# A change to a kernel

A Trainium2 kernel in raw Bass. Each change is traced through the code before it is run; then its result is given, and at the end why.

## The inputs

From the reference program:

~~~python
D_MODEL = 2048
BATCH = 1
SEQ = 256
DEPTH = 1
CHUNK = 64
MLSTM_HEADS = 8
MLSTM_WIDTH = D_MODEL
MLSTM_HEAD_DIM = MLSTM_WIDTH // MLSTM_HEADS
QK_CONV_WIDTH = 4
POOL_GROUPS = 4
POOL_WIDTH = D_MODEL // 2
POOL_GROUP_DIM = POOL_WIDTH // POOL_GROUPS
POOL_WINDOWS = (2, 4, 8, 16)
RMS_EPS = 1e-6
IN_SPLITS = (MLSTM_WIDTH, MLSTM_WIDTH, MLSTM_WIDTH, MLSTM_WIDTH, MLSTM_WIDTH,
             MLSTM_HEADS, MLSTM_HEADS, POOL_WIDTH, POOL_WIDTH, D_MODEL, D_MODEL)
IN_WIDTH = 5 * MLSTM_WIDTH + 2 * MLSTM_HEADS + 2 * POOL_WIDTH + 2 * D_MODEL
N_META = 16
D_MIX = D_MODEL
Q_BLOCK = 128
ROPE_THETA = 10000.0
A_HEADS = 8
A_QK_DIM = 64
A_V_DIM = 2 * A_QK_DIM
A_WIDTH = A_HEADS * A_V_DIM
B_HEADS = 8
B_Q_LORA = 512
B_KV_LORA = 256
B_NOPE = 128
B_ROPE = 64
B_V_DIM = 128
B_WIDTH = B_HEADS * B_V_DIM
A_Q_COLS = A_HEADS * 2 * A_QK_DIM
A_K_COLS = A_HEADS * 2 * A_QK_DIM
A_V_COLS = A_WIDTH
A_G_COLS = A_WIDTH
B_CQ_COLS = B_Q_LORA
B_CKV_COLS = B_KV_LORA
def setup_inputs(seed=0):
    out = dict(first_inputs(seed))
    for name, value in second_inputs(seed + 1).items():
        if name != "x":
            out[name + "_2"] = value
    return out
def setup_inputs(seed=0):
    import zlib
    import numpy as np
    out = dict(_drawn_inputs(seed))
    spreads = {}
    factors = {'mlstm_i_bias': 64.0,
     'qk_conv_b': 8.0,
     'mlstm_norm_w': 2.725,
     'attn_norm_w_2': 6.274,
     'diff_lambda_2': 2.871,
     'diff_subln_w_2': 32.357,
     'mla_q_norm_w_2': 8.0,
     'mla_kv_norm_w_2': 8.0,
     'final_norm_w_2': 8.195}
    for name, (base, spread) in spreads.items():
        noise = np.random.default_rng([zlib.crc32(name.encode()), seed]).standard_normal(out[name].shape)
        drawn = base * np.exp(spread * noise) if base else spread * noise
        out[name] = jnp.asarray(drawn.astype(out[name].dtype))
    for name, factor in factors.items():
        out[name] = (out[name] * factor).astype(out[name].dtype)
    return out
~~~

## The kernel

This version passes the check below. Parts that the changes do not touch are left out, as marked.

~~~python
import math
import numpy as np
import concourse.bass as bass
from concourse import mybir
F32 = mybir.dt.float32
F32R = mybir.dt.float32r
ACT = mybir.ActivationFunctionType
ALU = mybir.AluOpType
AX = mybir.AxisListType
P = 128
D = 2048
S = 256
META = 16
L2 = S + META
KC = D // P
TOK = S // P
H = 8
HD = D // H
VW = HD + 1
EPS = 1e-6
LAM0 = 0.8 - 0.6 * math.exp(-0.3 * 0)
MLA_SCALE = (128 + 64) ** -0.5
COLS = 512
SLOT_KC = 2
SLOT = SLOT_KC * COLS
RING = 4
LEAD = 3
# ... lines 28 to 67 left out
LAYOUTS = slot_layouts()
# ... lines 69 to 81 left out
SMALL, SMALL_W = packed((
# ... lines 83 to 86 left out
CONST, CONST_W = packed((
    ("ones", 128), ("dmask", 384), ("inv", 64), ("rel", KEYS),
    ("slope", 8), ("cos", L2), ("sin", L2), ("rot", 128)))
def build_program(nc, ctx, x, meta, w_stream, w_gates, pool_w, small_in, const_in, post_w, final_w, out):
    x1_dram = nc.dram_tensor("x1_kept", (P, TOK, D), F32, kind="Internal").ap()
    BASE = 16512
    R_X, R_C, R_Y, R_Z, R_V, R_T = 51200, 86016, 118784, 151552, 167936, 184384
    KB4 = 4096
    def sb(name, shape, dt, offset):
        return nc.alloc_sbuf_tensor_at(name, shape, dt, offset=BASE + offset)
# ... lines 97 to 102 left out
    xh = sb("xh", [P, KC, S], F32R, R_X)
    xl = sb("xl", [P, KC, S], F32R, R_X + 16384)
# ... lines 105 to 129 left out
    work = [sb(f"work{b}", [P, 4, S], F32, R_T + b * 4352) for b in range(4)]
# ... lines 131 to 135 left out
    cqn = sb("cqn", [P, TOK, COLS], F32, R_T)
    sqs = sb("sqs", [P, COLS], F32, R_T + 4352)
    sqk = sb("sqk", [P, 2, L2], F32, R_T + 4352)
    diagk = sb("diagk", [P, L2], F32, R_T + 2 * 4352)
    stat = sb("stat", [P, 144], F32, T4)
    x2h = sb("x2h", [P, KC, L2], F32R, R_X)
    x2l = sb("x2l", [P, KC, L2], F32R, R_X + 17408)
    metan = sb("metan", [META, D], F32, R_V)
    metasq = sb("metasq", [META, D], F32, R_T)
    metat = sb("metat", [P, KC, META], F32, R_V + 8192)
    aq = sb("aq", [P, H, S], F32, R_C)
    ak = sb("ak", [P, H, L2], F32, R_C + 8192)
    kn = sb("kn", [P, H, L2], F32, R_C + 16896)
# ... lines 149 to 154 left out
    qn = sb("qn", [P, H, S], F32, R_Y + 24576)
    ckvf = sb("ckvf", [P, 3, L2], F32, R_Z)
    avt = sb("avt", [P, H, L2], F32, R_Z + 4608)
    gates = sb("gates", [P, KC, S], F32, R_Z)
# ... lines 159 to 174 left out
    yn = sb("yn", [P, TOK, D], F32, R_C)
    finalw = sb("finalw", [P, D], F32, R_C + 16384)
    x1r = sb("x1r", [P, TOK, D], F32, R_Y)
    ps = nc.alloc_psum_tensor("ps", [P, 8, 512], F32)
    def sm(name, a=0, n=None):
        lo, hi = SMALL[name]
        return small[:, lo + a:lo + a + (n or hi - lo - a)]
    def cn(name, a=0, n=None, p=P):
# ... lines 183 to 192 stand in the diff
        if name not in sems:
            sems[name] = ctx.enter_context(nc.semaphore(name))
        return sems[name]
    raw_in = [sem(f"raw_in{r}") for r in range(RING)]
    wh_done = sem("wh_done")
    split_done = sem("split_done")
    slots_done = sem("slots_done")
    s_tile = sem("first_tile_summed")
    psum_free = [sem("psum_free0"), sem("psum_free1")]
# ... lines 202 to 210 left out
    FIRST_G = group_numbers()
    def pe_group(pe, n, frees, out_at, moving, tiles, tokens, ring=0, kcs=KC, cols=COLS, before=None,
                 chunk=lambda kc: kc, first_tile_early=False, like=None):
        hi, lo = moving
# ... lines 215 to 217 left out
        for k, turn_of in steps:
# ... lines 219 to 230 left out
            for c in range(SLOT_KC):
# ... lines 232 to 241 left out
                else:
                    two = tokens.stop - tokens.start <= S
                    for j in range(cols // P):
                        f = slice(j * P, (j + 1) * P)
                        st = a and (j % 2 == 0 or not two)
                        free(c, j)
                        pe.matmul(out_at(j), whr[:, c, f], hi[:, kc, tokens], start=st, stop=False,
                                  skip_group_check=True)
                        pe.matmul(out_at(j), whr[:, c, f], lo[:, kc, tokens], start=False, stop=False,
                                  skip_group_check=True)
                        last = pe.matmul(out_at(j), wlr[:, c, f], hi[:, kc, tokens], start=False, stop=z,
                                         skip_group_check=True)
            if not tiles or turn_of[-1] == len(tiles) - 1:
# ... lines 255 to 260 stand in the diff
        return lambda m: ps[:, first + m, 0:width]
    def banks(parity):
        return ps[:, 2 * parity:2 * parity + 2, :].rearrange("p b (j s) -> p (b j) s", j=2)
    s_x, s_small, s_const, s_wg = [sem("x_in0"), sem("x_in1")], sem("small_in"), sem("const_in"), sem("wg_in")
    s_x_squares, s_x_mean, s_rstd, s_x_normed = sem("x_squares"), sem("x_mean"), sem("x_rstd"), sem("x_normed")
    s_x_turned, s_x_high, s_x_low = sem("x_turned"), sem("x_high"), sem("x_low")
# ... lines 267 to 278 left out
    s_ga, s_gb, s_merged = sem("ga_sigmoid"), sem("gb_sigmoid"), sem("merged")
    s_out_squares, s_post, s_x_again = sem("out_squares"), sem("post_w_in"), sem("x_again")
    s_out_mean, s_out_rstd, s_x1 = sem("out_mean"), sem("out_rstd"), sem("x1_done")
    s_out = sem("stored")
# ... lines 283 to 291 stand in the diff
    s_cqs, s_cqm, s_cqr, s_cqn, s_cqt, s_cql = (sem("cq_squares"), sem("cq_mean"), sem("cq_rstd"),
                                                sem("cq_normed"), sem("cq_turned"), sem("cq_low"))
    s_avt, s_avm, s_avn = sem("av_kept"), sem("av_turned"), sem("av_done")
    s_qpr, s_qpm, s_qp, s_l1, s_l2, s_lam = (sem("qp_raw"), sem("qp_rotated"), sem("qp_done"), sem("lambda_sums"), sem("lambda_exp"),
                                                   sem("lambda_done"))
    s_gsum, s_gs, s_gate = sem("gate_summed"), sem("gate_sigmoid"), sem("gate_done")
    pair = {name: sem("pair_" + name) for name in (
        "queries", "scores_d", "scores_m", "max_d", "exp_d", "mix", "max_m", "exp_m", "turned_d", "kept_d",
        "sums_d", "squares", "mean", "rstd", "scale", "normed_d", "back_d", "out_d", "turned_m", "kept_m",
# ... lines 301 to 307 left out
    def _(sp):
# ... lines 309 to 315 left out
        with sp.Fori(1, SLOTS // RING) as i:
            for r in range(RING):
                sp.wait_ge(split_done, i * RING + (r - RING + 1))
                sp.dma_start(raw[r][:, :, :], w_stream[bass.ds(i * RING + r, 1), :, :, :].rearrange(
                    "o p c n -> p (o c) n")).then_inc(raw_in[r], 16)
        for n in range(SLOTS - SLOTS % RING, SLOTS):
            sp.wait_ge(split_done, n - RING + 1)
            sp.dma_start(raw[n % RING][:, :, :], w_stream[n]).then_inc(raw_in[n % RING], 16)
# ... lines 324 to 328 left out
        sp.wait_ge(s_xkept, 16)
        sp.wait_ge(s_out, 4 * 16)
    @block.tensor
# ... lines 332 to 343 stand in the diff
        by_feature(xn, s_x_normed, s_x_turned, [(m, b) for m in range(TOK) for b in range(3)])
        def groups(name, i, moving, token_kinds=(), before=None):
            kinds = dict((a, b) for a, b, _ in STAGES)[name]
# ... lines 347 to 350 left out
            for j, kind in enumerate(kinds):
                by_token = kind in token_kinds
                pe_group(pe, FIRST[name] + i * per + off,
                         [(psum_free[j % 2], FIRST_G[name] // 2 + i * (len(kinds) // 2) + j // 2, 0)],
                         whole_bank(2 * (j % 2)) if by_token else half_bank(j % 2), moving[kind],
                         [slice(m * P, (m + 1) * P) for m in range(TOK)] if by_token else None, slice(0, S),
                         kcs=slots_of(kind) * SLOT_KC, like=FIRST[name] + one * per + off,
                         first_tile_early=name == "WO" and not in_loop and (i, j) == (1, 1), before=before and (lambda k, j=j, kind=kind: before(j, kind, k)))
                off += slots_of(kind)
# ... lines 360 to 367 stand in the diff
        pe.wait_ge(s_wgl, 1)
        for kc in range(KC):
            o = ps[0:GATE_W, 4, 0:S]
            pe.matmul(o, wgh[:, kc, :], xh[:, kc, :], start=kc == 0, stop=False)
            pe.matmul(o, wgl[:, kc, :], xh[:, kc, :], start=False, stop=False)
            last = pe.matmul(o, wgh[:, kc, :], xl[:, kc, :], start=False, stop=kc == KC - 1)
# ... lines 374 to 432 left out
        def merged_there(i, j, k):
            pe.wait_ge(s_merged, (k * SLOT_KC + SLOT_KC - 1) // 4 + 1)
            if i == 1 and j == 0 and k == 2:
                pe.wait_ge(s_meta_normed, 1)
                for c in range(KC):
                    last = turn(ps[:, 6, c * META:(c + 1) * META], metan[:, c * P:(c + 1) * P], META)
# ... lines 439 to 442 left out
        uses = [FIRST_G["CKQ"] // 2, FIRST_G["CKQ"] // 2]
        X2 = (x2h, x2l)
# ... lines 445 to 457 stand in the diff
            for parity in parities:
                uses[parity] += 1
        n = FIRST["CKQ"]
        pe_group(pe, n, [(psum_free[0], uses[0], 0)], whole_bank(0), X2, xtok, None, before=x2_there)
        used(0)
        pe_group(pe, n + GROUP, [(psum_free[1], uses[1], 0)], whole_bank(2, L2), X2, None, slice(0, L2), cols=384)
        used(1)
        def second(stage, j, k):
# ... lines 466 to 472 left out
            if stage == "AK" and j == 0 and k == 7:
                pe.wait_ge(s_ckd, 1)
                pe.matmul(ps[:, 6, 0:L2], cn("ones"), diagk[:, :], start=True, stop=True).then_inc(s_ckb, 1)
            if stage == "AV" and j == 0 and k == 2:
                pe.wait_ge(s_ckl, 1)
                pe.matmul(ps[:, 7, 0:L2], cn("rot"), ckvf[:, 2, :], start=True, stop=True).then_inc(s_krm, 1)
# ... lines 479 to 484 left out
            if stage == "AQ" and k == 3:
                pe.wait_ge(s_avt, j + 1)
# ... lines 487 to 646 left out
    def _(act):
        def drain():
            act.drain()
        def split(n, r, layout):
            act.wait_ge(raw_in[r], 16 * slot_turn(n, r) + 16)
            wait(act, slots_done, n - RING + 1)
            act.activation(slot_view(wh_at[r], layout), raw[r][:, :, :], ACT.Copy).then_inc(wh_done, 1)
        act.sem_inc(s_head_kept, 1)
        for m in range(TOK):
            act.wait_ge(s_x[m], 16)
# ... lines 657 to 674 stand in the diff
            act.wait_ge(s_y_summed, 2 * q + m + 1)
            act.activation(sqs[:, :], yn[:, m, q * COLS:(q + 1) * COLS], ACT.Square,
                           accum_out=stat[:, 12 + 4 * m + q:13 + 4 * m + q])
            act.drain().then_inc(s_y_squares, 1)
        def evac(kind, k, i, j, done):
            if kind == "qk":
                q = i * 2 + j
                if k == 0:
                    act.wait_ge(slots_done, done)
                    wait(act, s_qk, q)
                    for jj in range(4):
                        last = act.activation(
                            work[0][:, jj, :], banks(j)[:, jj, :], ACT.Identity,
                            bias=small[:, bass.ds(SMALL["conv_b"][0] + q * 4 + jj, 1)],
                            scale=small[:, bass.ds(SMALL["conv_w"][0] + q * 16 + 4 * jj + 3, 1)])
                    last.then_inc(s_conv_first, 1)
                if k == 3:
                    act.wait_ge(s_conv, q + 1)
                    act.activation(work[1][:, :, :], work[0][:, :, :], ACT.Sigmoid).then_inc(s_conv_sigmoid, 1)
            if kind == "v" and k == 0:
                act.wait_ge(slots_done, done)
# ... lines 696 to 700 left out
                last.then_inc(psum_free[j], 1)
            if kind == "o" and k == 0:
                act.wait_ge(slots_done, done)
# ... lines 704 to 706 left out
                act.activation(work[0][:, :, :], banks(0), ACT.Sigmoid).then_inc(psum_free[0], 1)
            if kind == "z" and k == 0:
                act.wait_ge(slots_done, done)
                act.activation(work[1][:, :, :], banks(1), ACT.Sigmoid).then_inc(s_z_sigmoid, 1)
            if kind == "u" and k == 0:
                act.wait_ge(slots_done, done)
                wait(act, s_pool, i)
                act.wait_ge(s_pad, 1)
                act.activation(upad[:, :, META:META + S], banks(0), ACT.Copy).then_inc(s_u_kept, 1)
                act.drain().then_inc(psum_free[0], 1)
            if kind == "zb" and k == 0:
                act.wait_ge(slots_done, done)
                act.wait_ge(s_y, 4)
                wait(act, s_yb_done, i)
                act.activation(work[1][:, :, :], banks(1), ACT.Sigmoid).then_inc(s_zb_sigmoid, 1)
            if kind == "ga" and k == 0:
                act.wait_ge(slots_done, done)
                wait(act, s_merged, i)
                if isinstance(i, int):
                    act.wait_ge(s_yb_done, 2)
                act.activation(work[0][:, :, :], banks(0), ACT.Sigmoid).then_inc(s_ga, 1)
                act.drain().then_inc(psum_free[0], 1)
            if kind == "gb" and k == 0:
                act.wait_ge(slots_done, done)
                act.activation(work[1][:, :, :], banks(0), ACT.Sigmoid).then_inc(s_gb, 1)
                act.drain().then_inc(psum_free[0], 1)
            if kind == "wo" and k == 0:
                act.wait_ge(slots_done, done)
                act.wait_ge(s_merged, 4)
                for m in range(TOK):
                    out_squares(i * 2 + j, m)
# ... lines 738 to 766 stand in the diff
                act.drain().then_inc(psum_free[0], 1)
                act.sem_inc(s_qpr, 1)
            if kind == "uv" and k == 0:
                act.wait_ge(slots_done, done)
                c = slice((j - 2) * COLS, (j - 1) * COLS)
                act.activation(vbn[:, 0:2, c], ps[:, 0:2, :], ACT.Copy)
                act.drain().then_inc(psum_free[0], 1)
                act.activation(vbn[0:META, 2, c], ps[0:META, 2, :], ACT.Copy)
                act.drain().then_inc(psum_free[1], 1)
            if kind == "g" and k == (1 if isinstance(i, int) and i == 3 else 3):
                act.wait_ge(s_gsum, i + 1)
                wait(act, s_gate, i)
                act.activation(work[0][:, :, :], gates[:, bass.ds(i * 4, 4), :], ACT.Sigmoid).then_inc(s_gs, 1)
# ... lines 780 to 786 left out
        def quarter(p, k, odd, late):
# ... lines 788 to 795 left out
            if k == 0:
                if first >= 1 and not late:
                    act.wait_ge(pair["scale"], p)
                    for m in range(TOK):
                        act.activation(ond[:, m, :], ps[:, 7, m * P:(m + 1) * P], ACT.Copy,
                                       scale=stat[:, b1 + 24 + m:b1 + 25 + m])
# ... lines 802 to 804 left out
                    for m in range(TOK):
                        act.activation(onm[:, m, :], ps[:, 6, m * P:(m + 1) * P], ACT.Copy,
                                       scale=stat[:, b1 + 32 + m:b1 + 33 + m])
# ... lines 808 to 821 left out
            if k == 3 and here and not late:
# ... lines 823 to 825 left out
                for m in range(TOK):
                    act.activation(ond[:, m, :], ps[:, 7, m * P:(m + 1) * P], ACT.Square,
                                   scale=stat[:, b + 12 + 2 * m:b + 13 + 2 * m],
                                   accum_out=stat[:, b + 18 + m:b + 19 + m])
# ... lines 830 to 835 stand in the diff
                act.activation(metasq[:, :], metan[:, :], ACT.Square, accum_out=stat[0:META, 24:25])
                act.drain().then_inc(s_meta_squares, 1)
            if kind == "ak" and j == 0 and k == 3:
# ... lines 839 to 844 left out
            if kind == "qk" and isinstance(i, int) and j == 0 and k == 4:
                act.wait_ge(s_wg, 16)
                act.activation(wgh[:, :, :], wg[:, :, :], ACT.Copy).then_inc(s_wgh, 1)
# ... lines 848 to 855 left out
            if kind == "v" and i == 1 and j == 0 and k == 5:
                act.wait_ge(s_gate_scanned, 1)
                act.activation(rows[:, 2, :], rows[:, 2, :], ACT.Exp, scale=-1.0).then_inc(s_gate_bound, 1)
            if kind in ("o", "z"):
# ... lines 860 to 863 left out
                if k == 4:
                    act.wait_ge(s_head_denominator, h + 1)
                    for m in range(TOK):
                        last = act.activation(ps[:, 5, m * S:m * S + S], ps[:, 6 + m, 0:HD], ACT.Square,
                                              scale=stat[:, 2 + m:3 + m], accum_out=stat[:, 4 + m:5 + m])
                    act.drain().then_inc(s_head_squares, 1)
                if k == 7:
                    act.wait_ge(s_head_turned, h + 1)
# ... lines 872 to 901 stand in the diff
            if kind == "w2" and i == 0 and j == 0 and k < 2:
                quarter(H, k, 0, True)
            if kind == "g" and isinstance(i, int) and i == 3 or kind == "w2" and i == 0 and j == 0:
                for turn, b in enumerate(OUT_ORDER):
                    if (kind, k) == HIGH_AT[turn]:
                        act.wait_ge(s_out_gated, turn + 1)
                        act.activation(oh[:, 4 * b:4 * b + 4, :], gates[:, 4 * b:4 * b + 4, :], ACT.Copy).then_inc(
                            s_out_high, 1)
        run(act, split, evac, attend, attend_late, {"CKQ": between})
# ... lines 911 to 913 left out
    def _(dve):
        tt, ts, stt = dve.tensor_tensor, dve.tensor_scalar, dve.scalar_tensor_tensor
        def drain():
            dve.drain()
        def split(n, r, layout):
            dve.wait_ge(wh_done, n + 1)
            tt(slot_view(wl_at[r], layout), raw[r][:, :, :], slot_view(wh_at[r], layout).bitcast(F32),
               ALU.subtract).then_inc(split_done, 1)
        for m in range(TOK):
            dve.wait_ge(s_x_squares, m + 1)
            ts(stat[:, m:m + 1], stat[:, m:m + 1], 1.0 / D, EPS, ALU.mult, ALU.add).then_inc(s_x_mean, 1)
            dve.wait_ge(s_rstd, m + 1)
# ... lines 926 to 940 stand in the diff
            dve.tensor_copy(hi, src)
            drain()
            tt(lo, src, hi.bitcast(F32), ALU.subtract).then_inc(s, 1)
        def y_sum(q, m):
            c = slice(q * COLS, (q + 1) * COLS)
            tt(yn[:, m, c], ps[:, 2 * (1 - q % 2) + m, :], x1r[:, m, c], ALU.add).then_inc(s_y_summed, 1)
        def evac(kind, k, i, j, done):
            if kind == "qk":
                q = i * 2 + j
                if k < 3:
# ... lines 951 to 957 left out
                    if k == 2:
                        last.then_inc(psum_free[j], 1)
# ... lines 960 to 962 left out
                if k == 4:
                    dve.wait_ge(s_conv_sigmoid, q + 1)
                    tt(qk[:, bass.ds(q * 4, 4), :], work[0][:, :, :], work[1][:, :, :], ALU.mult).then_inc(s_qk, 1)
            if kind == "z":
                t = work[2]
                if k == 1:
                    dve.wait_ge(s_z_sigmoid, i + 1)
                    tt(t[:, :, :], banks(1), work[1][:, :, :], ALU.mult).then_inc(psum_free[1], 1)
# ... lines 971 to 984 left out
            if kind == "u":
# ... lines 986 to 998 left out
                if k == 3:
# ... lines 1000 to 1006 left out
                    tt(pooled[:, :, 0:16], work[3][:, :, 0:16], u[:, :, META:META + 16], ALU.subtract).then_inc(
                        s_pool, 1)
                    drain()
            if kind == "zb":
                t = work[2]
                if k == 1:
                    dve.wait_ge(s_zb_sigmoid, i + 1)
                    tt(t[:, :, :], banks(1), work[1][:, :, :], ALU.mult).then_inc(psum_free[1], 1)
# ... lines 1015 to 1024 left out
            if kind == "pa" and k == 0:
                dve.wait_ge(slots_done, done)
                dve.wait_ge(s_ga, i + 1)
                tt(work[2][:, :, :], banks(1), work[0][:, :, :], ALU.mult).then_inc(psum_free[1], 1)
            if kind == "pb":
                if k == 0:
                    dve.wait_ge(slots_done, done)
                    dve.wait_ge(s_gb, i + 1)
                    tt(work[3][:, :, :], banks(1), work[1][:, :, :], ALU.mult).then_inc(psum_free[1], 1)
                    drain()
                if k == 1:
                    tt(work[2][:, :, :], work[2][:, :, :], work[3][:, :, :], ALU.add)
                    drain()
                if k == 2:
                    split_high_low(mh[:, bass.ds(i * 4, 4), :], ml[:, bass.ds(i * 4, 4), :], work[2][:, :, :], s_merged)
                    drain()
            if kind == "wo" and k == 1:
                q = i * 2 + j
                dve.wait_ge(s_out_squares, q + 1)
                dve.wait_ge(s_post, 16)
                c = slice(q * COLS, (q + 1) * COLS)
# ... lines 1046 to 1062 stand in the diff
                tt(g, g, work[0][:, :, :], ALU.mult).then_inc(s_gate, 1)
                drain()
            if kind == "w2" and k == 0:
                dve.wait_ge(slots_done, done)
# ... lines 1067 to 1069 left out
        def quarter(p, k, odd, late):
# ... lines 1071 to 1074 left out
            if k == 0 and not late:
                if first >= 1:
                    dve.wait_ge(pair["rstd"], p)
                    tt(stat[:, b1 + 24:b1 + 26], stat[:, b1 + 12:b1 + 16].rearrange("p (t c) -> p t c", c=2)[:, :, 0],
                       stat[:, b1 + 22:b1 + 24], ALU.mult).then_inc(pair["scale"], 1)
                if here:
# ... lines 1081 to 1088 left out
                    ts(stat[:, b + 4:b + 8], stat[:, b:b + 4], -0.125, None, ALU.mult).then_inc(pair["max_d"], 1)
# ... lines 1090 to 1109 left out
            if k == 1 and late:
                if here:
# ... lines 1112 to 1115 left out
                    for t, (lo, w) in enumerate(segs):
                        dve.tensor_reduce(stat[:, b + 26 + t:b + 27 + t], pm[odd][:, lo:lo + w], AX.X, ALU.max)
                    drain()
                    ts(stat[:, b + 28:b + 30], stat[:, b + 26:b + 28], -MLA_SCALE, None, ALU.mult).then_inc(
                        pair["max_m"], 1)
            if k == 3 and here and not late:
                dve.wait_ge(pair["exp_m"], p + 1)
                dve.reciprocal(stat[:, b + 32:b + 34], stat[:, b + 30:b + 32]).then_inc(pair["inverse_m"], 1)
                dve.wait_ge(pair["squares"], p + 1)
# ... lines 1125 to 1130 stand in the diff
                    ts(stat[0:META, 24:25], stat[0:META, 24:25], 1.0 / D, EPS, ALU.mult, ALU.add).then_inc(s_meta_mean, 1)
                if i == 1 and k == 0:
                    dve.wait_ge(s_meta_rstd, 1)
                    ts(metan[:, :], metan[:, :], stat[0:META, 25:26], None, ALU.mult).then_inc(s_meta_normed, 1)
                if i == 1 and k == 5:
# ... lines 1136 to 1141 stand in the diff
                tt(lt, lp[:, :, 0, :], lp[:, :, 1, :], ALU.mult)
                drain()
                dve.tensor_reduce(stat[:, 40:42], lt, AX.X, ALU.add).then_inc(s_l1, 1)
            if kind == "ak" and j == 0 and k == 7:
                dve.wait_ge(s_l2, 1)
                tt(stat[:, 42:43], stat[:, 41:42], stat[:, 40:41], ALU.subtract)
                drain()
                ts(stat[:, 42:43], stat[:, 42:43], -LAM0, None, ALU.add).then_inc(s_lam, 1)
            if kind == "ak" and j == 0 and k == 3:
                dve.wait_ge(s_cksum, 1)
                ts(stat[:, 30:33], ps[:, 5, 0:3], 1.0 / S, EPS, ALU.mult, ALU.add).then_inc(s_ckm, 1)
# ... lines 1153 to 1172 left out
            if kind == "av" and j == 0 and k == 5:
# ... lines 1174 to 1178 left out
                tt(kpe[:, :], kpe[:, :], f, ALU.add).then_inc(s_kpe, 1)
# ... lines 1180 to 1186 left out
            if kind == "aq" and k == 5:
                dve.wait_ge(s_avm, j + 1)
                if j == 0:
                    dve.wait_ge(s_xkept, 16)
# ... lines 1191 to 1194 left out
            if kind == "uk" and j == 1 and k == 0:
# ... lines 1196 to 1201 left out
                tt(qp[:, :, :], qp[:, :, :], work[2][:, :, :], ALU.add).then_inc(s_qp, 1)
# ... lines 1203 to 1212 left out
            if kind == "qk" and isinstance(i, int) and j == 0 and k == 5:
                dve.wait_ge(s_wgh, 1)
                tt(wgl[:, :, :], wg[:, :, :], wgh[:, :, :].bitcast(F32), ALU.subtract).then_inc(s_wgl, 1)
# ... lines 1216 to 1241 left out
            if kind in ("o", "z"):
# ... lines 1243 to 1264 left out
                if k == 5:
                    dve.wait_ge(s_head_squares, h + 1)
                    ts(stat[:, 6:8], stat[:, 4:6], 1.0 / HD, EPS, ALU.mult, ALU.add).then_inc(s_head_mean, 1)
                if k == 6:
# ... lines 1269 to 1271 left out
                    for m in range(TOK):
                        ts(hn[:, m, :], ps[:, 6 + m, 0:HD], stat[:, 10 + m:11 + m], None, ALU.mult)
                    dve.drain().then_inc(s_head_normed, 1)
        def row_mean(m, s):
# ... lines 1276 to 1281 stand in the diff
                dve.wait_ge(s_out_squares, 4 + m)
                row_mean(m, s_out_mean)
                tt(on[:, m, c3], ps[:, 2 + m, :], postw[:, c3], ALU.mult)
                if m == 1:
# ... lines 1286 to 1320 stand in the diff
            if kind == "w2" and i == 0 and j == 0 and k < 2:
                quarter(H, k, 0, True)
            if kind == "g" and isinstance(i, int) and i == 3 or kind == "w2" and i == 0 and j == 0:
                for turn, b in enumerate(OUT_ORDER):
                    c = slice(4 * b, 4 * b + 4)
                    if (kind, k) == HIGH_AT[turn]:
                        drain()
                        tt(gates[:, c, :], gates[:, c, :], oall[:, c, :], ALU.mult).then_inc(s_out_gated, 1)
        run(dve, split, evac, attend, attend_late, {"CKQ": between})
        for m in range(TOK):
            if m == 0:
                dve.wait_ge(s_tile, 2)
            else:
                dve.wait_ge(slots_done, SLOTS)
# ... lines 1335 to 1343 left out
    def _(pool):
        pool.memset(vn[:, :, :].rearrange("p m (h d) -> p m h d", h=H)[:, :, :, HD:VW], 1.0).then_inc(s_one, 1)
        half = sm("half", 0, 2)
        pool.wait_ge(s_small, 16)
        for m in range(TOK):
            pool.wait_ge(s_x_mean, m + 1)
            pool.tensor_tensor(stat[:, 2 + m:3 + m], stat[:, m:m + 1], half[:, 0:1], ALU.pow).then_inc(s_rstd, 1)
        def set_down(h):
            e = small[0:H, bass.ds(SMALL["ident"][0] + h, 1)]
            pool.tensor_tensor(mrow[:, :], rows[:, 0, :], e.to_broadcast([H, S]), ALU.mult).then_inc(s_head_keys, 1)
            pool.tensor_copy(kst[:, :, :], qk[:, bass.ds(h * 2 + KC, 2), :]).then_inc(s_head_keys, 1)
        def rstd(h):
            pool.wait_ge(s_head_mean, h + 1)
            pool.tensor_tensor(stat[:, 8:10], stat[:, 6:8], half, ALU.pow).then_inc(s_head_rstd, 1)
# ... lines 1358 to 1363 left out
            set_down(h + 1)
            rstd(h)
        pool.wait_ge(s_head_scores, H)
# ... lines 1367 to 1386 stand in the diff
        pool.wait_ge(s_ckm, 1)
        pool.tensor_tensor(stat[:, 33:36], stat[:, 30:33], const3, ALU.pow).then_inc(s_ckr, 1)
        def set_queries(p):
            pool.tensor_copy(qst[1][:, :], qn[:, bass.ds(p, 1), :].rearrange("p o s -> p (o s)")).then_inc(
                pair["queries"], 1)
            pool.drain()
            for b in range(2):
                r = slice(64 * b, 64 * b + 64)
                pool.tensor_copy(qhalf[b][r, :], aq[r, bass.ds(p, 1), :].rearrange("p o s -> p (o s)")).then_inc(
                    pair["queries"], 1)
            pool.drain()
        def set_rotated(t):
            pool.tensor_copy(qst[2][:, :], qp[:, bass.ds(t, 1), :].rearrange("p o s -> p (o s)")).then_inc(
                pair["queries"], 1)
        def pair_rstd(p, odd):
            b = 64 + 40 * odd
            pool.wait_ge(pair["mean"], p + 1)
            pool.tensor_tensor(stat[:, b + 22:b + 24], stat[:, b + 20:b + 22], half, ALU.pow).then_inc(pair["rstd"], 1)
# ... lines 1405 to 1428 left out
        for m in range(TOK):
            pool.wait_ge(s_y_mean, m + 1)
            pool.tensor_tensor(stat[:, 22 + m:23 + m], stat[:, 20 + m:21 + m], half[:, 0:1], ALU.pow).then_inc(s_y_rstd, 1)
def small_array(v):
    a = np.zeros((P, SMALL_W), np.float32)
    def put(name, m):
        lo, hi = SMALL[name]
# ... lines 1436 to 1456 left out
def const_array():
    a = np.zeros((P, CONST_W), np.float32)
    def put(name, m):
        lo, hi = CONST[name]
# ... lines 1461 to 1473 left out
    half = 32
# ... lines 1475 to 1485 left out
def stream_array(v):
# ... lines 1487 to 1495 left out
    aq, ak, av, ag = (groups(w2[:, i * 1024:(i + 1) * 1024]) for i in range(4))
    cq, bg = groups(w2[:, 4096:4608]), groups(w2[:, 4928:5952])
    kr = w2[:, 4864:4928]
    ckv = groups(np.concatenate([w2[:, 4608:4864], kr, kr, np.zeros((D, 128), w2.dtype)], 1))
    uq = v["w_uq_2"].reshape(512, H, 192)
    uqn, uqr = groups(uq[:, :, :P].reshape(512, 1024)), groups(uq[:, :, P:].reshape(512, 512))
    ukv = v["w_ukv_2"].reshape(256, H, 2, P)
    uk, uv = groups(ukv[:, :, 0].reshape(256, 1024)), groups(ukv[:, :, 1].reshape(256, 1024))
# ... lines 1504 to 1538 left out
~~~

## The check

Each version is built for the chip and then run in the instruction-level simulator with its race detector on. The run must end, and the outputs must be finite and agree with the reference within bounds. A version can fail by a data race, a semaphore race, a deadlock, NaN or inf, wrong values, a read of memory that it has not written, or a refusal by the build. The simulator fills memory that was never written with NaN and refuses most reads of bytes that still belong to an earlier tile.

## Change 1, to the kernel above

~~~diff
--- before.py
+++ after.py
@@ -183,10 +183,13 @@
         lo, hi = CONST[name]
         return const[0:p, lo + a:lo + a + (n or hi - lo - a)]
     ident = sm("ident")
+    r1row = cn("dmask", 0, L2)
+    def r1_over(n, a=0):
+        return r1row[:, a:L2].unsqueeze(1).to_broadcast([P, n, L2 - a])
     def spread(ap, n):
         return ap.unsqueeze(2).to_broadcast([ap.shape[0], ap.shape[1], n])
     on = sb("on", [P, TOK, D], F32, R_Z)
-    postw = sb("postw", [P, D], F32, R_X)
+    postw = sb("postw", [P, D], F32, R_T + 2 * 4352)
     xr = sb("xr", [P, TOK, D], F32, R_Y)
     sems = {}
     def sem(name):
@@ -255,6 +258,9 @@
                 last.then_inc(slots_done, 1)
             elif k == kcs // SLOT_KC - 1:
                 last.then_inc(s_tile, 1)
+    def turned_chunk(c):
+        bank = (4, 6, 2, 4)[c // 4] + c % 4 // 2
+        return ps[:, bank, (c % 2) * S:(c % 2) * S + S]
     def half_bank(parity):
         return lambda j: ps[:, 2 * parity + j // 2, (j % 2) * S:(j % 2) * S + S]
     def whole_bank(first, width=COLS):
@@ -283,9 +289,10 @@
     s_meta, s_meta_squares, s_meta_mean, s_meta_rstd, s_meta_normed, s_meta_turned, s_meta_kept = (sem("meta_in"), sem("meta_squares"), sem("meta_mean"),
                                                       sem("meta_rstd"), sem("meta_normed"), sem("meta_turned"),
                                                       sem("meta_kept"))
-    s_xkept, s_x1_squares, s_x1_mean, s_x1_rstd, s_x1_normed, s_x2_turned, s_x2_high, s_x2_low = (
-        sem("x1_kept"), sem("x1_squares"), sem("x1_mean"), sem("x1_rstd"), sem("x1_normed"), sem("x2_turned"),
+    s_xkept, s_x1_squares, s_x1_mean, s_x1_rstd, s_x2_turned, s_x2_high, s_x2_low = (
+        sem("x1_kept"), sem("x1_squares"), sem("x1_mean"), sem("x1_rstd"), sem("x2_turned"),
         sem("x2_high"), sem("x2_low"))
+    s_r1_diagonal, s_r1_spread, s_ckv_kept = sem("r1_diagonal"), sem("r1_spread"), sem("ckv_kept")
     s_cks, s_cksum, s_ckm, s_ckr, s_ckd, s_ckb, s_krm, s_ckl, s_kpe = (
         sem("ckv_squares"), sem("ckv_sums"), sem("ckv_mean"), sem("ckv_rstd"), sem("ckv_diagonal"),
         sem("ckv_spread"), sem("kr_rotated"), sem("ckv_low"), sem("kpe_done"))
@@ -332,12 +339,11 @@
     def _(pe):
         def turn(o, i, n=P):
             return pe.transpose(o, i, ident[0:n, 0:n])
-        def by_feature(rows_, made, s, parts):
+        def by_feature(rows_, made, s, parts, pieces=2):
             for m, b in parts:
-                pe.wait_ge(made, 2 * m + b // 2 + 1)
+                pe.wait_ge(made, pieces * m + b * pieces // 4 + 1)
                 for c in range(4 * b, 4 * b + 4):
-                    last = turn(ps[:, c // 2, (c % 2) * S + m * P:(c % 2) * S + (m + 1) * P],
-                                rows_[:, m, c * P:(c + 1) * P])
+                    last = turn(turned_chunk(c)[:, m * P:(m + 1) * P], rows_[:, m, c * P:(c + 1) * P])
                 if m == TOK - 1:
                     last.then_inc(s, 1)
         last_block = [(m, 3) for m in range(TOK)]
@@ -360,8 +366,9 @@
         X, Y, Z = (xh, xl), (yh, yl), (zh, zl)
         def x_there(j, kind, k):
             if j == 0 and k == 1:
+                pe.wait_ge(s_x_low, 2)
                 by_feature(xn, s_x_normed, s_x_turned, last_block)
-            pe.wait_ge(s_x_low, (k * SLOT_KC + SLOT_KC - 1) // 4 + 1)
+            pe.wait_ge(s_x_low, k + 1)
         groups("QK", 0, {"qk": X}, before=x_there)
         with pe.Fori(1, 4) as i:
             groups("QK", i, {"qk": X})
@@ -445,13 +452,18 @@
         xtok = [slice(META, META + P), slice(META + P, L2)]
         pe.wait_ge(psum_free[0], uses[0])
         pe.wait_ge(s_meta_kept, 1)
-        by_feature(on, s_x1_normed, s_x2_turned, [(0, 0)])
-        pe.wait_ge(psum_free[1], uses[1])
-        by_feature(on, s_x1_normed, s_x2_turned, [(m, b) for b in range(3) for m in range(TOK)][1:])
+        by_feature(xr, s_x1, s_x2_turned, [(0, 0), (0, 1), (1, 0)], 4)
         def x2_there(k):
             if k == 1:
-                by_feature(on, s_x1_normed, s_x2_turned, last_block)
-            pe.wait_ge(s_x2_low, (k * SLOT_KC + SLOT_KC - 1) // 4 + 1)
+                pe.wait_ge(psum_free[1], uses[1])
+                pe.wait_ge(s_x2_low, 2)
+                by_feature(xr, s_x1, s_x2_turned, [(1, 1), (0, 2), (1, 2)], 4)
+            if k == 2:
+                by_feature(xr, s_x1, s_x2_turned, [(0, 3), (1, 3)], 4)
+            if k == 7:
+                pe.wait_ge(s_r1_diagonal, 1)
+                pe.matmul(ps[:, 7, 0:S], cn("ones"), diagk[:, 0:S], start=True, stop=True).then_inc(s_r1_spread, 1)
+            pe.wait_ge(s_x2_low, k + 1)
         def both():
             return [(psum_free[0], uses[0], 0), (psum_free[1], uses[1], 2)]
         def used(*parities):
@@ -657,18 +669,18 @@
             act.activation(xsq[:, m, :], xn[:, m, :], ACT.Square, accum_out=stat[:, m:m + 1]).then_inc(s_x_squares, 1)
         split(0, 0, LAYOUTS[0])
         def high_parts(hi, b, name, s):
-            for j in range(4):
-                c = 4 * b + j
-                last = act.activation(hi[:, c, :], ps[:, c // 2, (c % 2) * S:(c % 2) * S + S], ACT.Copy,
-                                      scale=sm(name, c, 1))
-            last.then_inc(s, 1)
+            for p in range(2 * b, 2 * b + 2):
+                for c in (2 * p, 2 * p + 1):
+                    last = act.activation(hi[:, c, :], turned_chunk(c), ACT.Copy,
+                                          scale=sm(name, c, 1))
+                last.then_inc(s, 1)
         for b in range(4):
             act.wait_ge(s_x_turned, b + 1)
             high_parts(xh, b, "norm_pre", s_x_high)
             if b + 1 < LEAD:
                 split(b + 1, b + 1, LAYOUTS[b + 1])
         def out_squares(q, m):
-            act.activation(ps[:, 4 + m, :], ps[:, 2 * (q % 2) + m, :], ACT.Square,
+            act.activation(work[1][:, 0:2, :].rearrange("p a s -> p (a s)"), ps[:, 2 * (q % 2) + m, :], ACT.Square,
                            accum_out=stat[:, 12 + 4 * m + q:13 + 4 * m + q])
             act.drain()
         def y_squares(q, m):
@@ -738,29 +750,26 @@
                 act.drain().then_inc(s_out_squares, 1)
             if kind == "ckv" and k == 0:
                 act.wait_ge(slots_done, done)
-                act.activation(ckvf[:, :, :], ps[:, 2:5, 0:L2], ACT.Copy)
-                act.drain().then_inc(psum_free[1], 1)
+                act.wait_ge(s_ckv_kept, 1)
                 act.activation(sqk[:, :, :], ckvf[:, 0:2, :], ACT.Square).then_inc(s_cks, 1)
             if kind == "cq" and k == 0:
                 act.wait_ge(slots_done, done)
-                act.activation(cqn[:, :, :], ps[:, 0:2, :], ACT.Copy)
+                act.wait_ge(s_x1_rstd, 1)
+                for m in range(TOK):
+                    act.activation(cqn[:, m, :], ps[:, m, :], ACT.Copy, scale=stat[:, 28 + m:29 + m])
                 act.drain().then_inc(psum_free[0], 1)
                 for m in range(TOK):
                     act.activation(sqs[:, :], cqn[:, m, :], ACT.Square, accum_out=stat[:, 36 + m:37 + m])
                     drain()
                 act.drain().then_inc(s_cqs, 1)
-            if kind in ("ak", "av", "uk") and k == 0:
+            if kind == "uk" and k == 0:
                 act.wait_ge(slots_done, done)
-                to = {"ak": ak, "av": avt, "uk": kn}[kind]
                 for b in range(2):
-                    act.activation(to[:, 4 * j + 2 * b:4 * j + 2 * b + 2, :], ps[:, 2 * b:2 * b + 2, 0:L2], ACT.Copy)
+                    act.activation(kn[:, 4 * j + 2 * b:4 * j + 2 * b + 2, :], ps[:, 2 * b:2 * b + 2, 0:L2], ACT.Copy)
                     act.drain().then_inc(psum_free[b], 1)
-                if kind == "av":
-                    act.sem_inc(s_avt, 1)
-            if kind in ("aq", "uq") and k == 0:
+            if kind == "uq" and k == 0:
                 act.wait_ge(slots_done, done)
-                to = aq if kind == "aq" else qn
-                act.activation(to[:, 4 * j:4 * j + 4, :], banks(j), ACT.Copy).then_inc(psum_free[j], 1)
+                act.activation(qn[:, 4 * j:4 * j + 4, :], banks(j), ACT.Copy).then_inc(psum_free[j], 1)
             if kind == "ur" and k == 0:
                 act.wait_ge(slots_done, done)
                 act.activation(work[1][:, :, :], banks(0), ACT.Copy)
@@ -830,6 +839,11 @@
                 act.drain().then_inc(pair["squares"], 1)
                 keep(pair["kept_m"], pair["turned_m"])
         def attend(kind, k, i, j):
+            if kind == "cq" and k in (1, 2):
+                x2_high_parts(k + 1)
+            if kind == "cq" and k == 3:
+                x1_squares(2)
+                x1_squares(3)
             if kind == "wo" and i == 0 and j == 0 and k == 4:
                 act.wait_ge(s_meta, 16)
                 act.wait_ge(s_merged, 4)
@@ -872,30 +886,29 @@
                     wait(act, s_y, i)
                     act.activation(work[3][:, 2 * j:2 * j + 2, :],
                                    ps[:, 4, :].rearrange("p (a s) -> p a s", a=2), ACT.Copy).then_inc(s_head_kept, 1)
+        def x1_squares(c):
+            m, q = c // 2, slice(c % 2 * 1024, c % 2 * 1024 + 1024)
+            act.wait_ge(s_x1, 2 * c + 2)
+            act.activation(work[0][:, :, :].rearrange("p a s -> p (a s)"), xr[:, m, q], ACT.Square,
+                           scale=D ** -0.5, accum_out=stat[:, 44 + c:45 + c])
+            act.drain().then_inc(s_x1_squares, 1)
+        def x2_high_parts(b):
+            act.wait_ge(s_x2_turned, b + 1)
+            high_parts(x2h[:, :, META:L2], b, "attn_norm", s_x2_high)
         def between():
-            def x1_squares(c):
-                m, q = c // 2, slice(c % 2 * 1024, c % 2 * 1024 + 1024)
-                act.wait_ge(s_x1, c + 1)
-                act.activation(work[0][:, :, :].rearrange("p a s -> p (a s)"), xr[:, m, q], ACT.Square,
-                               scale=D ** -0.5, accum_out=stat[:, 44 + c:45 + c])
-                act.drain().then_inc(s_x1_squares, 1)
             n = FIRST["CKQ"]
             act.wait_ge(s_tile, 1)
             out_squares(3, 0)
             act.drain().then_inc(s_out_squares, 1)
-            x1_squares(0)
-            x1_squares(1)
+            for t in range(LEAD):
+                split(n + t, (n + t) % RING, LAYOUTS[n + t])
             act.wait_ge(slots_done, n)
             out_squares(3, 1)
             act.drain().then_inc(s_out_squares, 1)
-            split(n, n % RING, LAYOUTS[n])
-            split(n + 1, (n + 1) % RING, LAYOUTS[n + 1])
-            x1_squares(2)
-            x1_squares(3)
-            split(n + 2, (n + 2) % RING, LAYOUTS[n + 2])
-            for b in range(4):
-                act.wait_ge(s_x2_turned, b + 1)
-                high_parts(x2h[:, :, META:L2], b, "attn_norm", s_x2_high)
+            x2_high_parts(0)
+            x1_squares(0)
+            x1_squares(1)
+            x2_high_parts(1)
         def attend_late(kind, k, i, j):
             if kind == "g":
                 quarter(i * 2 + k // 4, k % 4, k // 4, True)
@@ -926,15 +939,15 @@
             for q in (slice(0, D // 2), slice(D // 2, D)):
                 ts(xn[:, m, q], xn[:, m, q], stat[:, 2 + m:3 + m], None, ALU.mult).then_inc(s_x_normed, 1)
         split(0, 0, LAYOUTS[0])
-        def low_parts(lo, hi, b, name, s):
-            for j in range(4):
-                c = 4 * b + j
-                last = stt(out=lo[:, c, :], in0=ps[:, c // 2, (c % 2) * S:(c % 2) * S + S], scalar=sm(name, c, 1),
-                           in1=hi[:, c, :].bitcast(F32), op0=ALU.mult, op1=ALU.subtract)
-            last.then_inc(s, 1)
+        def low_parts(lo, hi, b, name, s_high, s):
+            for p in range(2 * b, 2 * b + 2):
+                dve.wait_ge(s_high, p + 1)
+                for c in (2 * p, 2 * p + 1):
+                    last = stt(out=lo[:, c, :], in0=turned_chunk(c), scalar=sm(name, c, 1),
+                               in1=hi[:, c, :].bitcast(F32), op0=ALU.mult, op1=ALU.subtract)
+                last.then_inc(s, 1)
         for b in range(4):
-            dve.wait_ge(s_x_high, b + 1)
-            low_parts(xl, xh, b, "norm_pre", s_x_low)
+            low_parts(xl, xh, b, "norm_pre", s_x_high, s_x_low)
             if b + 1 < LEAD:
                 split(b + 1, b + 1, LAYOUTS[b + 1])
         def split_high_low(hi, lo, src, s):
@@ -1046,17 +1059,32 @@
                 tt(on[:, :, c], ps[:, 2 * j:2 * j + 2, :],
                    postw[:, c].unsqueeze(1).to_broadcast([P, TOK, COLS]), ALU.mult).then_inc(psum_free[j], 1)
             if kind == "cq":
-                if k == 2:
+                if k == 3:
                     dve.wait_ge(s_cqs, 1)
                     ts(stat[:, 36:38], stat[:, 36:38], 1.0 / COLS, EPS, ALU.mult, ALU.add).then_inc(s_cqm, 1)
-                if k == 4:
+                if k == 5:
                     dve.wait_ge(s_cqr, 1)
                     for m in range(TOK):
                         ts(cqn[:, m, :], cqn[:, m, :], stat[:, 38 + m:39 + m], None, ALU.mult)
                     dve.drain().then_inc(s_cqn, 1)
+            if kind == "ckv" and k == 0:
+                dve.wait_ge(slots_done, done)
+                tt(ckvf[:, :, :], ps[:, 2:5, 0:L2], r1_over(3), ALU.mult).then_inc(psum_free[1], 1)
+                dve.drain().then_inc(s_ckv_kept, 1)
+            if kind in ("ak", "av") and k == 0:
+                dve.wait_ge(slots_done, done)
+                to = ak if kind == "ak" else avt
+                for b in range(2):
+                    tt(to[:, 4 * j + 2 * b:4 * j + 2 * b + 2, :], ps[:, 2 * b:2 * b + 2, 0:L2], r1_over(2),
+                       ALU.mult).then_inc(psum_free[b], 1)
+                if kind == "av":
+                    dve.drain().then_inc(s_avt, 1)
+            if kind == "aq" and k == 0:
+                dve.wait_ge(slots_done, done)
+                tt(aq[:, 4 * j:4 * j + 4, :], banks(j), r1_over(4, META), ALU.mult).then_inc(psum_free[j], 1)
             if kind == "g" and k == 0:
                 dve.wait_ge(slots_done, done)
-                dve.tensor_copy(gates[:, bass.ds(i * 4, 4), :], banks(0)).then_inc(s_gsum, 1)
+                tt(gates[:, bass.ds(i * 4, 4), :], banks(0), r1_over(4, META), ALU.mult).then_inc(s_gsum, 1)
             if kind == "g" and k == (2 if isinstance(i, int) and i == 3 else 4):
                 dve.wait_ge(s_gs, i + 1)
                 g = gates[:, bass.ds(i * 4, 4), :]
@@ -1125,6 +1153,24 @@
                 ts(stat[:, b + 20:b + 22], stat[:, b + 18:b + 20], 1.0 / P, EPS, ALU.mult, ALU.add).then_inc(
                     pair["mean"], 1)
         def attend(kind, k, i, j):
+            if kind == "cq" and k in (1, 2):
+                x2_low_parts(k + 1)
+            if kind == "cq" and k == 4:
+                dve.wait_ge(s_x1_squares, 4)
+                for m in range(TOK):
+                    ts(stat[:, 26 + m:27 + m], stat[:, 44 + 2 * m:45 + 2 * m], stat[:, 45 + 2 * m:46 + 2 * m], EPS,
+                       ALU.add, ALU.add)
+                dve.drain().then_inc(s_x1_mean, 1)
+            if kind == "cq" and k == 6:
+                dve.wait_ge(s_x1_rstd, 1)
+                for m in range(TOK):
+                    ts(diagk[:, m * P:(m + 1) * P], ident, stat[:, 28 + m:29 + m], None, ALU.mult)
+                dve.drain().then_inc(s_r1_diagonal, 1)
+                dve.memset(r1row[:, 0:META], 1.0)
+            if kind == "ckv" and k == 1:
+                dve.wait_ge(s_r1_spread, 1)
+                dve.tensor_copy(r1row[:, META:L2], ps[:, 7, 0:S])
+                drain()
             if kind == "wo" and j == 0:
                 if i == 0 and k == 6:
                     dve.wait_ge(s_meta_squares, 1)
@@ -1136,6 +1182,10 @@
                     dve.wait_ge(s_meta_turned, 1)
                     tt(metat[:, :, :], ps[:, 6, 0:S].rearrange("p (c s) -> p c s", c=KC), spread(sm("attn_norm"), META),
                        ALU.mult).then_inc(s_meta_kept, 1)
+                    drain()
+                    dve.tensor_copy(x2h[:, :, 0:META], metat[:, :, :])
+                    drain()
+                    tt(x2l[:, :, 0:META], metat[:, :, :], x2h[:, :, 0:META].bitcast(F32), ALU.subtract)
             if kind == "ak" and j == 0 and k == 1:
                 lp = sm("lambda").rearrange("p (a b d) -> p a b d", a=2, b=2)
                 lt = work[3][:, 3, 0:128].rearrange("p (a d) -> p a d", a=2)
@@ -1276,6 +1326,8 @@
             dve.tensor_reduce(stat[:, 20 + m:21 + m], stat[:, 12 + 4 * m:16 + 4 * m], AX.X, ALU.add)
             drain()
             ts(stat[:, 20 + m:21 + m], stat[:, 20 + m:21 + m], 1.0 / D, EPS, ALU.mult, ALU.add).then_inc(s, 1)
+        def x2_low_parts(b):
+            low_parts(x2l[:, :, META:L2], x2h[:, :, META:L2], b, "attn_norm", s_x2_high, s_x2_low)
         def between():
             c3 = slice(3 * COLS, D)
             def mean(m):
@@ -1286,35 +1338,24 @@
                     dve.drain().then_inc(psum_free[1], 1)
                 else:
                     drain()
-            def x1_rows(m):
+            def x1_rows(m, pieces):
                 dve.wait_ge(s_out_rstd, m + 1)
-                for q in (slice(0, D // 2), slice(D // 2, D)):
-                    stt(out=xr[:, m, q], in0=on[:, m, q], scalar=stat[:, 22 + m:23 + m], in1=xr[:, m, q],
+                for q in pieces:
+                    c = slice(q * COLS, (q + 1) * COLS)
+                    stt(out=xr[:, m, c], in0=on[:, m, c], scalar=stat[:, 22 + m:23 + m], in1=xr[:, m, c],
                         op0=ALU.mult, op1=ALU.add).then_inc(s_x1, 1)
-            def x1_scale(m):
-                dve.wait_ge(s_x1_squares, 2 * m + 2)
-                ts(stat[:, 26 + m:27 + m], stat[:, 44 + 2 * m:45 + 2 * m], stat[:, 45 + 2 * m:46 + 2 * m], EPS,
-                   ALU.add, ALU.add).then_inc(s_x1_mean, 1)
-                dve.wait_ge(s_x1_rstd, m + 1)
-                for q in (slice(0, D // 2), slice(D // 2, D)):
-                    ts(on[:, m, q], xr[:, m, q], stat[:, 28 + m:29 + m], None, ALU.mult).then_inc(s_x1_normed, 1)
             n = FIRST["CKQ"]
             dve.wait_ge(s_x_again, 16)
             mean(0)
-            x1_rows(0)
+            x1_rows(0, range(4))
+            split(n, n % RING, LAYOUTS[n])
             mean(1)
-            x1_scale(0)
-            x1_rows(1)
-            split(n, n % RING, LAYOUTS[n])
-            x1_scale(1)
-            split(n + 1, (n + 1) % RING, LAYOUTS[n + 1])
-            split(n + 2, (n + 2) % RING, LAYOUTS[n + 2])
-            dve.tensor_copy(x2h[:, :, 0:META], metat[:, :, :])
-            drain()
-            tt(x2l[:, :, 0:META], metat[:, :, :], x2h[:, :, 0:META].bitcast(F32), ALU.subtract)
-            for b in range(4):
-                dve.wait_ge(s_x2_high, b + 1)
-                low_parts(x2l[:, :, META:L2], x2h[:, :, META:L2], b, "attn_norm", s_x2_low)
+            x1_rows(1, range(3))
+            x2_low_parts(0)
+            x1_rows(1, [3])
+            for t in range(1, LEAD):
+                split(n + t, (n + t) % RING, LAYOUTS[n + t])
+            x2_low_parts(1)
         def attend_late(kind, k, i, j):
             if kind == "g":
                 quarter(i * 2 + k // 4, k % 4, k // 4, True)
@@ -1367,20 +1408,20 @@
         pool.memset(upad[:, :, 0:META], 0.0).then_inc(s_pad, 1)
         pool.dma_start(poolw[:, :, :], pool_w).then_inc(s_pool_w_in, 16)
         rstd(H - 1)
+        pool.dma_start(metan[:, :], meta).then_inc(s_meta, 16)
         pool.wait_ge(slots_done, FIRST["WO"])
+        pool.wait_ge(s_merged, 4)
         pool.dma_start(postw[:, :], post_w).then_inc(s_post, 16)
         pool.dma_start(xr[:, :, :], x.rearrange("(m p) d -> p m d", p=P)).then_inc(s_x_again, 16)
-        pool.dma_start(metan[:, :], meta).then_inc(s_meta, 16)
         pool.wait_ge(s_meta_mean, 1)
         pool.tensor_tensor(stat[0:META, 25:26], stat[0:META, 24:25], sm("half", 0, 1)[0:META, :], ALU.pow).then_inc(s_meta_rstd, 1)
         for m in range(TOK):
             pool.wait_ge(s_out_mean, m + 1)
             pool.tensor_tensor(stat[:, 22 + m:23 + m], stat[:, 20 + m:21 + m], half[:, 0:1], ALU.pow).then_inc(s_out_rstd, 1)
-        for m in range(TOK):
-            pool.wait_ge(s_x1_mean, m + 1)
-            pool.tensor_tensor(stat[:, 28 + m:29 + m], stat[:, 26 + m:27 + m], half[:, 0:1], ALU.pow).then_inc(s_x1_rstd, 1)
-        pool.wait_ge(s_x1, 4)
+        pool.wait_ge(s_x1, 8)
         pool.dma_start(x1_dram, xr[:, :, :]).then_inc(s_xkept, 16)
+        pool.wait_ge(s_x1_mean, 1)
+        pool.tensor_tensor(stat[:, 28:30], stat[:, 26:28], half, ALU.pow).then_inc(s_x1_rstd, 1)
         const3 = sm("half", 0, 3)
         pool.wait_ge(s_cqm, 1)
         pool.tensor_tensor(stat[:, 38:40], stat[:, 36:38], half, ALU.pow).then_inc(s_cqr, 1)
~~~

### Trace

**Step 1. The hunks.**
- `r1row` aliases columns 0..271 of const "dmask". `postw` moves from R_X to R_T+8704.
- `turned_chunk` gives block 0 banks 4,5; block 1 banks 6,7; block 2 banks 2,3; block 3 banks 4,5.
- `s_x1_normed` goes. `s_r1_diagonal`, `s_r1_spread` and `s_ckv_kept` arrive.
- `by_feature` gains `pieces`. `s_x_low`, `s_x_high` and their x2 twins now count pairs (8).
- PE turns raw `xr` and spreads the rstd by a matmul into bank 7.
- ACT: `out_squares` writes to `work[1]`; the squares, splits and high parts are reordered; the ckv, ak, av and aq evacuations leave it.
- DVE: those evacuations multiply by `r1_over`; the x1 rstd is handled during cq; the meta columns of x2h/x2l are written during WO.
- Pool: the `metan` load is earlier, `postw` waits for `s_merged`, and one pow covers the x1 rstd.

**Step 2. Does moved `postw` hit live scratch?** It takes 8192 bytes, R_T+8704..16896, which is `work[2]` and `work[3]`. Their last readers before WO are the pb steps, ending in `split_high_low(... work[2] ..., s_merged)`. Pool waits `s_merged` 4 before the DMA. `metasq` ends at R_T+8192, below it. `diagk` shares its start, but DVE writes it at cq k=6, after its own last `postw` read in `mean(1)` and a drain. `stat` at T4 was already beside the four work buffers. No overlap in time is left.

**Step 3. `out_squares` into `work[1]`.** The view is 2 x 256 = 512 columns, matching one bank. DVE's last read of `work[1]` before `out_squares` is pb k=0. ACT waits `s_merged` 4 in evac "wo". `metasq` and `sqs` are other ACT writes, with drains between. Banks 4,5 are thus free for turned block 0.

**Step 4. First norm, bank reuse.** Blocks 0,1,2 go to 4,5 / 6,7 / 2,3. The last block returns to 4,5 at QK j=0 k=1, after `pe.wait_ge(s_x_low, 2)`; both pairs of block 0 are then read by ACT and DVE. The k=0 matmuls need low 1, k=1 needs 2, k=7 needs 8, each slot covering chunks 2k and 2k+1. Group j=1 writes banks 2,3 only after low 8. The gate matmul in bank 4 comes later still. For the engines, pair p occupies exactly one bank, and DVE waits `s_high` p+1 while ACT moves to pair p+1 in another bank. That satisfies the bank × quadrant collision rule in the Trainium skill's PSUM page.

**Step 5. Is the x2 chain circular?** DVE gives `s_x1` 1..4 for m=0, splits n, gives 5..7, then runs `x2_low_parts(0)`, giving low 1,2. PE's first turns want 1, 2 and 5, and give `s_x2_turned` 1. ACT needs turned 1 for high parts 0. PE k=0 needs split n and low 1: both exist. PE k=1 needs `psum_free[1]` (from `mean(1)`), low 2, and `s_x1` 6, 3, 7: all given before DVE can block. It raises turned to 2, then 3. ACT's `x2_high_parts(1)` then runs, and DVE's `x2_low_parts(1)` gives low 3,4. PE k=2 wants `s_x1` 4 and 8, then low 3. Blocks 2 and 3 come from `attend` at cq k=1 and 2, for PE k=4..7.

The body of `run` is left out. The printed waits (wo k=4, ck statistics in ak) agree only with `attend` receiving the current group and `evac` the previous one.

**Step 6. ACT's early splits.** `split(n+2)` waits `slots_done` n-1, placed before `out_squares(3, 1)`. The second WO tile releases those slots without ACT, since all WO weights are already split when `s_tile` fires. DVE's `mean(0)` needs only `s_out_squares` 4, given before the splits. `mean(1)` needs 5, which follows `slots_done` n. SP's raw loads need splits at most n-1. The chain advances.

**Step 7. Bank reuse in x2.** Block 3 enters 4,5 at k=2 after low 2. Block 2 enters 2,3 after `psum_free[1]`, which follows DVE's reads of the last WO result. Block 1 enters bank 6 after `s_meta_kept`. The rstd matmul enters bank 7 at k=7; k=6 already waited low 7, beyond block 1's 4. The ckv group writes 2,3,4 after low 8, so it never meets bank 7, which DVE copies at ckv k=1.

**Step 8. The rstd path.** ACT squares 2 and 3 at cq k=3; DVE waits 4 at k=4 and increments `s_x1_mean`. Pool first waits `s_x1` 8 (complete in `between`), then takes one pow on `stat[:, 26:28]`. DVE waits `s_x1_rstd` at k=6, builds `diagk`, and PE spreads at k=7. `x1_squares(2)` and `(3)` write `work[0]`, which is `cqn`; `cqn` is first written later by ACT itself. The cq evacuation waits `s_x1_rstd` and scales rows by `stat[:, 28+m]`.

**Step 9. Is every consumer of x2 scaled?** cq is scaled by row; ckv, ak, av, aq and g through `r1_over`. The uq, ur, uk and uv groups take normed cq or ckv, and w2 takes the attention output. Meta columns get 1.0 from `dve.memset(r1row[:, 0:META], 1.0)`, and `metan` was normalised already. The diagonal under a ones matmul puts token t's rstd in column t of every partition. Algebra holds.

**Step 10. Operands and signals.** `r1_over(3)` is [P,3,272] against `ps[:, 2:5, 0:L2]`; `r1_over(4, META)` is [P,4,256] against `banks(j)`. Each multiply has one PSUM input, which the Trainium skill's PSUM page permits for VectorE. `s_ckv_kept` comes from a drain after the multiply, and ACT waits it before squaring. `s_avt` remains one per j. `psum_free` increments change engine, but PE waits for the previous one before the group that yields the next, so no wait can be met by a stray one.

**Step 11. Early x2 meta columns.** They lie in R_X..R_X+34816, over `xh` and `xl`. At WO i=1 k=5 all X groups are finished, and `postw` has left. `mh` and `ml` have hidden addresses; they must coexist with X while ga and gb use it, so they are not there. A drain separates the x2h write from its bitcast read.

**Step 12. Earlier `metan`.** It overwrites R_V, thought to be `vn`'s place (the declaration is left out). Pool issues it after `rstd(H - 1)`, whose wait on `s_head_mean` H follows DVE's k=4 reads and ACT's squares of the last head's PSUM result, hence PE's `vn` read. Whether a pool-stage buffer shares R_V is in left-out lines.

**Step 13. The dmask alias.** `r1row` is overwritten at cq k=6 and ckv k=1 and lives through G. Do the second mixer's masks still read "dmask"? The printed quarter code shows none; lines 1090 to 1109 are left out. The array also holds `rel` of width KEYS for that mixer. No printed line reads the old contents afterwards.

**Step 14. Weighing.** Printed waits close the bank rotation, the interleaved x2 chain and the scaling. The riskiest new access is block 3 turned into banks 4,5, closed by `pe.wait_ge(s_x2_low, 2)`. What remains are unseen users of "dmask" and R_V, which would appear as wrong values, a refused read or a race. The forecast is a pass.

Verdict before the run: it passes the check (chance of passing: 79 in 100).

### Result

The version passed the check. It also gave the right result on a Trainium2 chip.

## Why change 1 passed

A near version failed with a data race:

~~~text
PsumBankConflict: PSUM bank conflict (core 0): PE WRITE(ps) and the earlier Activation READ(ps) both use PSUM bank 1, partitions 0-31, and nothing orders them: the earlier instruction is Activation instruction #7 and engine PE is only synchronized with Activation instructions through #5.
Prior Instruction I-7464 : ACT Activation out=[dt.float32r@xh_61_set+768:[[4096, 128], [1, 256]]] in=[dt.float32@ps_set+768:[[4096, 128], [1, 256]], 0, dt.float32@small_92_set+3:[[613, 128], [1, 1]], 0] func=ActivationFunctionType.Copy  update:S[x_high]++1
[cut]
~~~

From that version to this one (the hunks that bear on the fault; one other is left out):

~~~diff
--- before.py
+++ after.py
@@ -259,4 +259,7 @@
             elif k == kcs // SLOT_KC - 1:
                 last.then_inc(s_tile, 1)
+    def turned_chunk(c):
+        bank = (4, 6, 2, 4)[c // 4] + c % 4 // 2
+        return ps[:, bank, (c % 2) * S:(c % 2) * S + S]
     def half_bank(parity):
         return lambda j: ps[:, 2 * parity + j // 2, (j % 2) * S:(j % 2) * S + S]
@@ -341,6 +344,5 @@
                 pe.wait_ge(made, pieces * m + b * pieces // 4 + 1)
                 for c in range(4 * b, 4 * b + 4):
-                    last = turn(ps[:, c // 2, (c % 2) * S + m * P:(c % 2) * S + (m + 1) * P],
-                                rows_[:, m, c * P:(c + 1) * P])
+                    last = turn(turned_chunk(c)[:, m * P:(m + 1) * P], rows_[:, m, c * P:(c + 1) * P])
                 if m == TOK - 1:
                     last.then_inc(s, 1)
@@ -365,4 +367,5 @@
         def x_there(j, kind, k):
             if j == 0 and k == 1:
+                pe.wait_ge(s_x_low, 2)
                 by_feature(xn, s_x_normed, s_x_turned, last_block)
             pe.wait_ge(s_x_low, k + 1)
@@ -668,5 +672,5 @@
             for p in range(2 * b, 2 * b + 2):
                 for c in (2 * p, 2 * p + 1):
-                    last = act.activation(hi[:, c, :], ps[:, c // 2, (c % 2) * S:(c % 2) * S + S], ACT.Copy,
+                    last = act.activation(hi[:, c, :], turned_chunk(c), ACT.Copy,
                                           scale=sm(name, c, 1))
                 last.then_inc(s, 1)
@@ -940,5 +944,5 @@
                 dve.wait_ge(s_high, p + 1)
                 for c in (2 * p, 2 * p + 1):
-                    last = stt(out=lo[:, c, :], in0=ps[:, c // 2, (c % 2) * S:(c % 2) * S + S], scalar=sm(name, c, 1),
+                    last = stt(out=lo[:, c, :], in0=turned_chunk(c), scalar=sm(name, c, 1),
                                in1=hi[:, c, :].bitcast(F32), op0=ALU.mult, op1=ALU.subtract)
                 last.then_inc(s, 1)
~~~

The tightest place is the start of the first QK group. `pe.wait_ge(s_x_low, k + 1)` now lets PE start at k=0 after one pair, and `half_bank(0)` writes banks 0 and 1. The line that keeps this safe is `bank = (4, 6, 2, 4)[c // 4] + c % 4 // 2`: no turned chunk lies in bank 0 or 1. Pair 1 (chunks 2 and 3) sits in bank 5.

The near version used `c // 2`, so pair 1 sat in bank 1. Its message names the Activation that reads `ps_set+768` and writes `xh_61_set+768`, which is chunk 3 in bank 1. It is instruction #7, while PE is synchronized only through #5, the end of pair 0, which `s_x_low` 1 implies. The PE instruction is not printed; likely it is a k=0 matmul of the first QK group.

The new map uses banks 4 and 5 twice, for blocks 0 and 3. `pe.wait_ge(s_x_low, 2)` ahead of `last_block` covers that, and `x2_there` repeats it with `s_x2_low`.

The deciding rule is in the message: PE and Activation may not use one bank and the same partitions unordered. The PSUM page of the Trainium skill says the same per bank × quadrant.

The trace in hindsight. The forecast was right. Step 4 decided it, with the block banks, the wait for low 2 and group j=1 after low 8. It left unsaid that group j=0 writes banks 0 and 1, which the map keeps free, and step 14 ranked only the reuse of banks 4 and 5.

Step 5 is false in "low 2, and `s_x1` 6, 3, 7: all given before DVE can block". Low 2 comes from `x2_low_parts(0)`, which itself waits `s_x2_high` 2, and `s_x1` 5 to 8 follow the wait for `s_out_rstd` 2. The chain still advances.

Step 5 (`run`), step 11 (`mh`, `ml`), step 12 (R_V) and step 13 ("dmask") rested on left-out lines. The pass settles them for the simulator; the correct chip run is one run without a fault seen.

To carry over. When a PE wait is loosened from a block of chunks to a pair, list the PSUM banks that the first released matmul group writes and check that ScalarE and VectorE have finished with each of them. If chunks are moved to other banks to achieve this, check the wait before each reused bank too.
